# A change to a kernel

A Trainium2 kernel in Tile for eight cores. Each change is traced through the code before it is run; then its result is given, and at the end why.

## The inputs

From the reference program:

~~~python
D_MODEL = 1024
BATCH = 1
SEQ = 512
DEPTH = 1
D_CONV = 1024
CONV_K = 31
D_RNN = 1280
LRU_HEADS = 16
LRU_BLOCK = D_RNN // LRU_HEADS
LRU_CONV_K = 4
LRU_C = 8.0
D_FF = ((int(math.ceil(8 * D_MODEL / 3)) + 255) // 256) * 256
IN_SPLITS = (2 * D_CONV, D_RNN, D_RNN, D_MODEL, D_MODEL)
D_IN = sum(IN_SPLITS)
EPS = 1e-6
kernel_name = "hybrid_conformer_conv_rglru_gated_block"
_drawn_inputs = setup_float32
def setup_float32(seed: int = 0) -> dict:
    key = jax.random.key(0)
    ks = jax.random.split(key, 32)
    f32 = jnp.float32
    L = DEPTH
    def nrm(k, shape, fan_in, scale=1.0):
        return jax.random.normal(k, shape, f32) * (scale * fan_in ** -0.5)
    def small(k, shape, s=0.02):
        return jax.random.normal(k, shape, f32) * s
    x = jax.random.normal(ks[0], (BATCH, SEQ, D_MODEL), f32)
    a0 = jax.random.uniform(ks[16], (L, D_RNN), f32, 0.9, 0.999)
    lru_lambda = jnp.log(a0) - jnp.log1p(-a0)
    return {
        "x": x,
        "norm1_g": 1.0 + small(ks[1], (L, D_MODEL)),
        "w_in": nrm(ks[2], (L, D_MODEL, D_IN), D_MODEL),
        "b_in": small(ks[3], (L, D_IN)),
        "conv_dw_w": nrm(ks[4], (L, CONV_K, D_CONV), CONV_K),
        "conv_dw_b": small(ks[5], (L, D_CONV)),
        "conv_ln_g": 1.0 + small(ks[6], (L, D_CONV)),
        "conv_ln_b": small(ks[7], (L, D_CONV)),
        "conv_w_out": nrm(ks[8], (L, D_CONV, D_MODEL), D_CONV),
        "conv_b_out": small(ks[9], (L, D_MODEL)),
        "lru_conv_w": nrm(ks[10], (L, LRU_CONV_K, D_RNN), LRU_CONV_K),
        "lru_conv_b": small(ks[11], (L, D_RNN)),
        "lru_wa": nrm(ks[12], (L, LRU_HEADS, LRU_BLOCK, LRU_BLOCK), LRU_BLOCK),
        "lru_ba": small(ks[13], (L, D_RNN)),
        "lru_wx": nrm(ks[14], (L, LRU_HEADS, LRU_BLOCK, LRU_BLOCK), LRU_BLOCK),
        "lru_bx": small(ks[15], (L, D_RNN)),
        "lru_lambda": lru_lambda,
        "lru_w_out": nrm(ks[17], (L, D_RNN, D_MODEL), D_RNN),
        "w_mix_out": nrm(ks[18], (L, D_MODEL, D_MODEL), D_MODEL),
        "norm2_g": 1.0 + small(ks[19], (L, D_MODEL)),
        "ffn_w1": nrm(ks[20], (L, D_MODEL, D_FF), D_MODEL),
        "ffn_w3": nrm(ks[21], (L, D_MODEL, D_FF), D_MODEL),
        "ffn_w2": nrm(ks[22], (L, D_FF, D_MODEL), D_FF),
        "norm_f_g": 1.0 + small(ks[23], (D_MODEL,)),
    }
def setup_float32(seed=0):
    import zlib
    import numpy as np
    out = dict(_drawn_inputs(seed))
    spreads = {}
    factors = {'norm1_g': 5.179,
     'b_in': 2.971,
     'conv_dw_b': 16.362,
     'conv_ln_g': 40.078,
     'conv_ln_b': 42.212,
     'conv_b_out': 30.379,
     'lru_conv_b': 11.073,
     'lru_ba': 41.321,
     'lru_bx': 35.742,
     'norm2_g': 16.303,
     'norm_f_g': 24.489}
    for name, (base, spread) in spreads.items():
        noise = np.random.default_rng([zlib.crc32(name.encode()), seed]).standard_normal(out[name].shape)
        drawn = base * np.exp(spread * noise) if base else spread * noise
        out[name] = __import__('jax').numpy.asarray(drawn.astype(out[name].dtype))
    for name, factor in factors.items():
        out[name] = (out[name] * factor).astype(out[name].dtype)
    return out
def setup_inputs():
    return {k: jnp.asarray(v).astype(jnp.bfloat16) for k, v in setup_float32(0).items()}
~~~

## The kernel

This version passes the check below.

~~~python
from concourse import bass, mybir
from concourse.masks import make_identity
AF = mybir.ActivationFunctionType
ALU = mybir.AluOpType
E = mybir.EngineType
BF = mybir.dt.bfloat16
F32 = mybir.dt.float32
EIGHT = ("core_a", "core_b", "hbm")
GROUPS = [list(range(8))]
EPS = 1e-6
def input_shard_spec():
    return {
        "conv_dw_w": (None, None, EIGHT),
        "conv_dw_b": (None, EIGHT),
        "lru_conv_w": (None, None, EIGHT),
        "lru_conv_b": (None, EIGHT),
        "lru_wa": (None, EIGHT, None, None),
        "lru_wx": (None, EIGHT, None, None),
        "lru_ba": (None, EIGHT),
        "lru_bx": (None, EIGHT),
        "lru_lambda": (None, EIGHT),
        "ffn_w1": (None, None, EIGHT),
        "ffn_w3": (None, None, EIGHT),
        "ffn_w2": (None, EIGHT, None),
    }
def bc(ap, dim, n):
    a = ap.unsqueeze(dim)
    shape = list(a.shape)
    shape[dim] = n
    return a.broadcast_to(shape)
def kernel(tc, ins, outs):
    nc = tc.nc
    out = outs[0]
    from contextlib import ExitStack
    with ExitStack() as es:
        es.enter_context(nc.allow_low_precision("bf16 activations"))
        es.enter_context(nc.allow_non_contiguous_dma("weight slices"))
        es.enter_context(tc.manual_schedule(engines={E.PE, E.Activation, E.DVE, E.Pool}))
        P = es.enter_context(tc.sbuf_pool(name="sb", bufs=1))
        PS = es.enter_context(tc.psum_pool(name="ps", bufs=8))
        reuse = dict(hs="junk0", gel0="junk1", gel1="thg", snd_h0="s8a", snd_h1="s8b",
                     xc="x0", xg="a_sb", xn="T0", un="T1", ma="hT3", mb="hT4", squ="u2", sqx="hT6", x2r="hT7",
                     s1_0="x0", s1_1="x1", s1_2="x2", s3_0="hT0", s3_1="hT1", s3_2="hT2", sl_0="hT3", sl_1="hT4",
                     sl_2="s8a", fT0="a_sb", fT1="u2", fT2="s8b", snd_f0="T0", snd_f1="T1", snd_f2="A0",
                     jo="hT5", snd_o="hT1", th00="x0", th01="x1", th10="x2", th11="x3", tha="y0",
                     snd_g="y1", mw2="U", mw6="junk0", w1_0="w_gab")
        def sb(shape, dt, name):
            return P.tile(shape, dt, name=name, tag=reuse.get(name, name))
        def ps(shape=(128, 512), dt=F32):
            return PS.tile(list(shape), dt, name="ps", tag="ps")
        def mm(o, l, r, start, stop, **kw):
            nc.tensor.matmul(o, lhsT=l, rhs=r, start=start, stop=stop, skip_group_check=True, **kw)
        rcv_g = sb([128, 8, 2, 64], BF, "rcv_g")
        rcv_h = [sb([80, 8, 64], BF, f"rcv_h{h}") for h in range(2)]
        rcv_u = sb([128, 8, 64], BF, "rcv_u")
        rcv_x = [sb([128, 8, 2, 64], BF, f"rcv_x{i}") for i in range(4)]
        rcv_r = sb([128, 8, 64], F32, "rcv_r")
        NP = ((0, 256), (256, 128), (384, 128))
        rcv_f = [sb([128, 8, n], BF, f"rcv_f{i}") for i, (o, n) in enumerate(NP)]
        rcv_o = [sb([128, 8, 256], BF, f"rcv_o{i}") for i in range(2)]
        shared = [rcv_g, *rcv_h, rcv_u, *rcv_x, rcv_r, *rcv_f, *rcv_o]
        cc = es.enter_context(
            tc.collective(replica_groups=GROUPS, shared_outs=[t[:] for t in shared], sems=len(shared))
        )
        nsem = [0]
        def a2a(dst, src):
            s = cc.sems[nsem[0]]
            nsem[0] += 1
            inc = cc.remote_dma_broadcast_einops(dst, src, remote_sem=s, rearrange="R p S f -> S p R f")
            cc.wait_inc(s, inc, acquire=[dst])
        def ag(dst, src):
            s = cc.sems[nsem[0]]
            nsem[0] += 1
            inc = cc.remote_dma_broadcast_einops(dst, src, remote_sem=s, repeat="R p f -> S p R f")
            cc.wait_inc(s, inc, acquire=[dst])
        r1 = sb([8, 128], BF, "r1")
        nc.scalar.dma_start(out=r1[:], in_=ins["norm1_g"][0].rearrange("(k p) -> k p", p=128))
        rA = sb([14, 80], BF, "rA")
        rB = sb([6, 80], BF, "rB")
        rC = sb([34, 128], BF, "rC")
        rD = sb([26, 128], BF, "rD")
        x_sb = [sb([128, 1024], BF, f"x{i}") for i in range(4)]
        for i in range(4):
            nc.sync.dma_start(out=x_sb[i][:], in_=ins["x"][0, i * 128:(i + 1) * 128, :])
        nc.sync.dma_start(out=rA[4:12, :], in_=ins["lru_conv_w"][0].rearrange("k (h p) -> (k h) p", p=80))
        nc.sync.dma_start(out=rA[12:14, :], in_=ins["lru_conv_b"][0].rearrange("(h p) -> h p", p=80))
        pid = nc.sync.partition_id()
        b_in = ins["b_in"]
        for j, c in ((0, 2048), (2, 3328)):
            nc.sync.dma_start(out=rA[j:j + 2, :],
                              in_=b_in[0, bass.ds(pid * 160 + c, 160)].rearrange("(h p) -> h p", p=80))
        epst = sb([128, 1], F32, "epst")
        nc.gpsimd.memset(epst[:], EPS)
        ident = sb([128, 128], BF, "ident")
        make_identity(nc, ident[:])
        U = sb([128, 4, 540], BF, "U")
        nc.gpsimd.memset(U[:, :, 0:32], 0.0)
        zp = [sb([80, 515], BF, f"zp{h}") for h in range(2)]
        for h in range(2):
            nc.gpsimd.memset(zp[h][:, 0:3], 0.0)
        W4 = sb([128, 4, 8], F32, "W4")
        nc.gpsimd.memset(W4[:], 0.0)
        for o, n in ((4, "lru_lambda"), (0, "lru_ba"), (2, "lru_bx")):
            nc.gpsimd.dma_start(out=rB[o:o + 2, :], in_=ins[n][0].rearrange("(h p) -> h p", p=80))
        nc.gpsimd.dma_start(out=rC[0:31, :], in_=ins["conv_dw_w"][0])
        nc.gpsimd.dma_start(out=rC[31:32, :], in_=ins["conv_dw_b"][:, :])
        wab = [sb([80, 2, 80], BF, n) for n in ("lwa", "lwx")]
        for t, n in zip(wab, ("lru_wa", "lru_wx")):
            nc.gpsimd.dma_start(out=t[:], in_=ins[n][0].rearrange("h i j -> i h j"))
        w_in = ins["w_in"][0].rearrange("(k p) c -> p k c", p=128)
        def win(off, per, name, pieces):
            t = sb([128, 8, per], BF, name)
            n = 8 // pieces
            for i in range(pieces):
                nc.sync.dma_start(out=t[:, i * n:(i + 1) * n, :],
                                  in_=w_in[:, i * n:(i + 1) * n, bass.ds(pid * per + off, per)])
            return t
        w_rx = win(2048, 160, "w_rx", 2)
        w_a = win(0, 128, "w_a", 2)
        for j, c in ((32, 0), (33, 1024)):
            nc.sync.dma_start(out=rC[j:j + 1, :], in_=b_in[:, bass.ds(pid * 128 + c, 128)])
        w_g = win(1024, 128, "w_g", 2)
        w_rg = win(3328, 160, "w_rg", 2)
        nc.sync.dma_start(out=rD[0:2, :], in_=b_in[0, bass.ds(pid * 256 + 4608, 256)].rearrange("(b p) -> b p", p=128))
        w_gab = win(4608, 256, "w_gab", 2)
        x_own = sb([64, 1024], BF, "x_own")
        nc.sync.dma_start(out=x_own[:], in_=ins["x"][0, bass.ds(pid * 64, 64), :])
        lw = sb([80, 16, 1024], BF, "lw")
        lwv = ins["lru_w_out"][0].rearrange("(r h p) c -> p h r c", p=80, h=2)
        for h in range(2):
            for i in range(2):
                nc.sync.dma_start(out=lw[:, h * 8 + i * 4:h * 8 + i * 4 + 4, :], in_=lwv[:, h, i * 4:(i + 1) * 4, :])
        bout = sb([1, 1024], BF, "bout")
        nc.sync.dma_start(out=bout[:], in_=ins["conv_b_out"][:, :])
        cw = sb([128, 8, 1024], BF, "cw")
        cwv = ins["conv_w_out"][0].rearrange("(k p) c -> p k c", p=128)
        for i in range(4):
            nc.sync.dma_start(out=cw[:, i * 2:(i + 1) * 2, :], in_=cwv[:, i * 2:(i + 1) * 2, :])
        mwv = ins["w_mix_out"][0].rearrange("(k p) c -> p k c", p=128)
        mwk = [None] * 8
        def load_mix(k, n):
            t = sb([128, n, 1024], BF, f"mw{k}")
            nc.sync.dma_start(out=t[:], in_=mwv[:, k:k + n, :])
            for i in range(n):
                mwk[k + i] = t[:, i, :]
        load_mix(0, 1)
        load_mix(1, 1)
        warm = sb([128, 1], F32, "warm")
        nc.scalar.activation(out=warm[:], in_=epst[:], func=AF.Sqrt)
        ones = sb([128, 128], BF, "ones")
        nc.vector.memset(ones[:], 1.0)
        pairs = sb([128, 128], F32, "pairs")
        sdel = sb([128, 32], BF, "sdel")
        nc.vector.tensor_tensor(out=sdel[:], in0=ident[:, 0:32], in1=ident[:, 32:64], op=ALU.add)
        for j in (2, 3):
            nc.vector.tensor_tensor(out=sdel[:], in0=sdel[:], in1=ident[:, j * 32:(j + 1) * 32], op=ALU.add)
        for a in range(2):
            nc.vector.tensor_tensor(out=pairs[:, a * 64:(a + 1) * 64], in0=ident[:, 0:64], in1=ident[:, 64:128],
                                    op=ALU.add)
        def turn(rows, n, w, name):
            t = ps((w, n), BF)
            nc.tensor.transpose(t[:], rows[:], ident[:n, :n])
            c = sb([w, n], F32, name)
            nc.vector.tensor_copy(out=c[:], in_=t[:])
            return c
        ss = [sb([128, 1], F32, f"ss{i}") for i in range(4)]
        rs = [sb([128, 1], F32, f"rs{i}") for i in range(4)]
        dg = [sb([128, 128], BF, f"dg{i}") for i in range(4)]
        junk = [sb([128, 1024], BF, f"junk{i}") for i in range(2)]
        def sq_act(i):
            nc.scalar.activation(out=junk[0][:], in_=x_sb[i][:], func=AF.Square, accum_out=ss[i][:])
        def sq_dve(i):
            nc.vector.scalar_tensor_tensor(out=junk[1][:], in0=x_sb[i][:], scalar=1.0, in1=x_sb[i][:],
                                           op0=ALU.mult, op1=ALU.mult, accum_out=ss[i][:])
        def rsq(i):
            nc.scalar.activation(out=ss[i][:], in_=ss[i][:], func=AF.Sqrt, scale=1.0 / 1024, bias=epst[:])
            nc.vector.reciprocal(out=rs[i][:], in_=ss[i][:])
            nc.vector.tensor_scalar(out=dg[i][:], in0=ident[:], scalar1=rs[i][:], scalar2=None, op0=ALU.mult)
        hT = [sb([128, 512], BF, f"hT{k}") for k in range(8)]
        def turn_x(half):
            tk = [ps() for _ in range(4)]
            for i in range(2):
                for k in range(8):
                    c = k % 2 * 256 + i * 128
                    mm(tk[k // 2][:, c:c + 128], x_sb[half * 2 + i][:, k * 128:(k + 1) * 128],
                       dg[half * 2 + i][:], i == 0 and k % 2 == 0, True)
            return [tk[k // 2][:, k % 2 * 256:k % 2 * 256 + 256] for k in range(8)]
        def evac_x(half, tk):
            for k in range(8):
                o = hT[k][:, half * 256:half * 256 + 256]
                if k % 2 == 0:
                    nc.scalar.activation(out=o, in_=tk[k], func=AF.Copy, scale=g1[:, k:k + 1])
                else:
                    nc.vector.tensor_scalar(out=o, in0=tk[k], scalar1=g1[:, k:k + 1], scalar2=None,
                                            op0=ALU.mult)
        def proj(w, c0, m, t=None, ks=range(8), ts=slice(0, 512)):
            t = ps() if t is None else t
            for k in ks:
                mm(t[:m, 0:ts.stop - ts.start], w[:, k, c0:c0 + m], hT[k][:, ts], k == 0, k == 7)
            return t
        sq_act(0)
        sq_dve(1)
        rsq(0)
        rsq(1)
        sq_act(2)
        g1 = turn(r1, 8, 128, "g1")
        cA = turn(rA, 14, 80, "cA")
        tkA = turn_x(0)
        sq_dve(3)
        rsq(2)
        rsq(3)
        evac_x(0, tkA)
        d4 = sb([80, 8, 80], BF, "d4")
        nc.gpsimd.tensor_tensor(out=d4[:], in0=bc(ident[:80, :80], 1, 8), in1=bc(cA[:, 4:12], 2, 80), op=ALU.mult)
        for o, n in ((2, "conv_ln_g"), (10, "conv_ln_b"), (18, "norm2_g")):
            nc.gpsimd.dma_start(out=rD[o:o + 8, :], in_=ins[n][0].rearrange("(k p) -> k p", p=128))
        half = (slice(0, 256), slice(256, 512))
        trx = [[ps(), ps()], None]
        for k in range(4):
            for h in range(2):
                proj(w_rx, h * 80, 80, trx[0][h], (k,), half[0])
        tkB = turn_x(1)
        evac_x(1, tkB)
        for k in range(4, 8):
            for h in range(2):
                proj(w_rx, h * 80, 80, trx[0][h], (k,), half[0])
        trx[1] = [ps(), ps()]
        for k in range(8):
            for h in range(2):
                proj(w_rx, h * 80, 80, trx[1][h], (k,), half[1])
        for q in range(2):
            nc.scalar.activation(out=zp[0][:, 3 + q * 256:259 + q * 256], in_=trx[q][0][:80, 0:256], func=AF.Identity,
                                 bias=cA[:, 0:1])
            nc.vector.tensor_scalar(out=zp[1][:, 3 + q * 256:259 + q * 256], in0=trx[q][1][:80, 0:256],
                                    scalar1=cA[:, 1:2], scalar2=None, op0=ALU.add)
        cB = turn(rB, 6, 80, "cB")
        ta = proj(w_a, 0, 128, None, range(0, 3))
        hb = sb([80, 4], F32, "hb")
        nc.vector.tensor_scalar(out=hb[:], in0=cB[:, 0:4], scalar1=0.5, scalar2=None, op0=ALU.mult)
        sp4 = sb([80, 2], F32, "sp4")
        t1 = sb([80, 2], F32, "t1")
        t2 = sb([80, 2], F32, "t2")
        lam = cB[:, 4:6]
        nc.vector.tensor_scalar(out=t1[:], in0=lam, scalar1=-1.0, scalar2=None, op0=ALU.mult)
        nc.vector.tensor_tensor(out=t1[:], in0=t1[:], in1=lam, op=ALU.min)
        nc.vector.tensor_scalar(out=t2[:], in0=lam, scalar1=-1.0, scalar2=0.0, op0=ALU.mult, op1=ALU.max)
        nc.scalar.activation(out=t1[:], in_=t1[:], func=AF.Exp)
        nc.scalar.activation(out=t1[:], in_=t1[:], func=AF.Ln, bias=1.0)
        xb = [sb([80, 512], BF, f"xb{h}") for h in range(2)]
        for h in range(2):
            t = ps()
            for k in range(4):
                mm(t[:80, :], d4[:, 2 * k + h, :], zp[h][:, k:k + 512], k == 0, k == 3)
            nc.vector.tensor_scalar(out=xb[h][:], in0=t[:80, :], scalar1=cA[:, 12 + h:13 + h], scalar2=None,
                                    op0=ALU.add)
        nc.vector.tensor_tensor(out=sp4[:], in0=t1[:], in1=t2[:], op=ALU.add)
        nc.vector.tensor_scalar(out=sp4[:], in0=sp4[:], scalar1=4.0, scalar2=None, op0=ALU.mult)
        cC = turn(rC, 34, 128, "cC")
        for g in range(4):
            for j in range(4):
                n = 8 if j < 3 else 7
                src = cC[32 * g:32 * (g + 1), (2 - j) % 4:31:4]
                nc.gpsimd.tensor_scalar(out=W4[32 * j:32 * (j + 1), g, 8 - n:8], in0=src[:, 0:n],
                                        scalar1=0.5, scalar2=None, op0=ALU.mult)
        cL = sb([128, 4, 8, 32], BF, "cL")
        nc.gpsimd.tensor_tensor(
            out=cL[:].rearrange("p g i c -> p (g i) c"),
            in0=bc(sdel[:], 1, 32),
            in1=bc(W4[:].rearrange("p g i -> p (g i)"), 2, 32),
            op=ALU.mult,
        )
        hbg = sb([128, 1], F32, "hbg")
        nc.vector.tensor_scalar(out=hbg[:], in0=cC[:, 33:34], scalar1=0.5, scalar2=None, op0=ALU.mult)
        th = [[sb([80, 512], F32, f"th{h}{gi}") for gi in range(2)] for h in range(2)]
        y = [sb([80, 512], F32, f"y{h}") for h in range(2)]
        T = [sb([80, 512], F32, f"T{h}") for h in range(2)]
        A = [sb([80, 512], F32, f"A{h}") for h in range(2)]
        A2 = [sb([80, 512], F32, f"A2{h}") for h in range(2)]
        V = T
        IX = [th[h][1] for h in range(2)]
        def gates(h):
            for gi in range(2):
                t = ps()
                mm(t[:80, :], wab[gi][:, h, :], xb[h][:], True, True)
                nc.scalar.activation(out=th[h][gi][:], in_=t[:80, :], func=AF.Tanh, scale=0.5,
                                     bias=hb[:, 2 * gi + h:2 * gi + h + 1])
        def decay(h):
            nc.scalar.activation(out=T[h][:], in_=y[h][:], func=AF.Tanh)
            nc.scalar.activation(out=A2[h][:], in_=y[h][:], func=AF.Exp, scale=-2.0)
            nc.scalar.activation(out=A[h][:], in_=y[h][:], func=AF.Exp, scale=-1.0)
        def y_of(h):
            nc.vector.tensor_scalar(out=y[h][:], in0=th[h][0][:], scalar1=1.0, scalar2=sp4[:, h:h + 1], op0=ALU.add,
                                    op1=ALU.mult)
        def ix_of(h):
            nc.vector.scalar_tensor_tensor(out=IX[h][:], in0=th[h][1][:], scalar=1.0, in1=xb[h][:], op0=ALU.add,
                                           op1=ALU.mult)
        def v_of(h):
            nc.vector.scalar_tensor_tensor(out=V[h][:], in0=A2[h][:], scalar=1.0, in1=T[h][:], op0=ALU.add,
                                           op1=ALU.mult)
        gates(0)
        y_of(0)
        proj(w_a, 0, 128, ta, range(3, 8))
        decay(0)
        gates(1)
        y_of(1)
        ix_of(0)
        a_sb = sb([128, 512], BF, "a_sb")
        nc.vector.tensor_scalar(out=a_sb[:], in0=ta[:], scalar1=cC[:, 32:33], scalar2=None, op0=ALU.add)
        tg = proj(w_g, 0, 128)
        thg = sb([128, 512], BF, "thg")
        nc.scalar.activation(out=thg[:], in_=tg[:], func=AF.Tanh, scale=0.5, bias=hbg[:])
        decay(1)
        v_of(0)
        u2 = sb([128, 512], BF, "u2")
        nc.vector.scalar_tensor_tensor(out=u2[:], in0=thg[:], scalar=1.0, in1=a_sb[:], op0=ALU.add, op1=ALU.mult)
        for g in range(4):
            for j in range(4):
                o = U[32 * j:32 * (j + 1), g, 28 + j:540]
                i_ = u2[32 * g:32 * (g + 1), 0:512 - j]
                (nc.gpsimd if j == 3 else nc.vector).tensor_copy(out=o, in_=i_)
        ix_of(1)
        v_of(1)
        for h in range(2):
            nc.scalar.activation(out=V[h][:], in_=V[h][:], func=AF.Sqrt, scale=0.25)
        hs = sb([80, 2, 512], BF, "hs")
        for h in range(2):
            nc.vector.tensor_tensor(out=IX[h][:], in0=IX[h][:], in1=V[h][:], op=ALU.mult)
            nc.vector.tensor_tensor_scan(out=hs[:, h, :], data0=A[h][:], data1=IX[h][:], initial=0.0,
                                         op0=ALU.mult, op1=ALU.add)
        trg = [proj(w_rg, 0, 80)]
        cD = turn(rD, 26, 128, "cD")
        hbd = sb([128, 2], F32, "hbd")
        nc.vector.tensor_scalar(out=hbd[:], in0=cD[:, 0:2], scalar1=0.5, scalar2=None, op0=ALU.mult)
        tcv = ps()
        for i in range(8):
            for g in range(4):
                mm(tcv[32 * g:32 * (g + 1), :], cL[:, g, i, :], U[:, g, 4 * i:4 * i + 512], i == 0, i == 7,
                   tile_position=(0, 32 * g))
        load_mix(2, 2)
        snd_u = sb([128, 512], BF, "snd_u")
        nc.scalar.activation(out=snd_u[:], in_=tcv[:], func=AF.Identity, bias=cC[:, 31:32])
        a2a(rcv_u[:], snd_u[:].rearrange("p (s t) -> p s t", s=8))
        trg.append(proj(w_rg, 80, 80))
        for h in range(2):
            gel = sb([80, 512], BF, f"gel{h}")
            nc.scalar.activation(out=gel[:], in_=trg[h][:80, :], func=AF.Gelu_apprx_tanh, bias=cA[:, 2 + h:3 + h])
            snd_h = sb([80, 512], BF, f"snd_h{h}")
            nc.vector.tensor_tensor(out=snd_h[:], in0=hs[:, h, :], in1=gel[:], op=ALU.mult)
            a2a(rcv_h[h][:], snd_h[:].rearrange("p (s t) -> p s t", s=8))
        load_mix(4, 2)
        load_mix(6, 2)
        snd_g = sb([128, 8, 2, 64], BF, "snd_g")
        tha = sb([128, 2, 512], BF, "tha")
        def gate_out(gi):
            t = proj(w_gab, gi * 128, 128)
            nc.scalar.activation(out=tha[:, gi, :], in_=t[:], func=AF.Tanh, scale=0.5, bias=hbd[:, gi:gi + 1])
            nc.vector.tensor_scalar(out=snd_g[:, :, gi, :], in0=tha[:, gi, :].rearrange("p (s t) -> p s t", s=8),
                                    scalar1=0.5, scalar2=0.5, op0=ALU.mult, op1=ALU.add)
        gate_out(0)
        f2 = lambda t: t[:].rearrange("p s h t -> p s (h t)")
        gate = rcv_g[:].rearrange("p r b t -> p (r b) t")
        squ = sb([128, 8, 64], BF, "squ")
        nc.scalar.activation(out=squ[:], in_=rcv_u[:], func=AF.Square)
        ps_mu = ps()
        for r in range(8):
            mm(ps_mu[:, 0:64], ones[:], rcv_u[:, r, :], r == 0, r == 7)
        ps_sq = ps()
        for r in range(8):
            mm(ps_sq[:, 0:64], ones[:], squ[:, r, :], r == 0, r == 7)
        ps_b = ps()
        def lru_out(h):
            for r in range(8):
                for c in range(8):
                    mm(ps_b[:, c * 64:(c + 1) * 64], lw[:, h * 8 + r, c * 128:(c + 1) * 128], rcv_h[h][:, r, :],
                       h == 0 and r == 0 and c == 0, h == 1 and r == 7)
        mu = sb([128, 64], F32, "mu")
        nc.vector.tensor_scalar(out=mu[:], in0=ps_mu[:, 0:64], scalar1=1.0 / 1024, scalar2=None, op0=ALU.mult)
        xc = sb([128, 8, 64], BF, "xc")
        nc.vector.tensor_tensor(out=xc[:], in0=rcv_u[:], in1=bc(mu[:], 1, 8), op=ALU.subtract)
        var = sb([128, 64], F32, "var")
        nc.vector.tensor_tensor(out=mu[:], in0=mu[:], in1=mu[:], op=ALU.mult)
        nc.vector.scalar_tensor_tensor(out=var[:], in0=ps_sq[:, 0:64], scalar=1.0 / 1024, in1=mu[:], op0=ALU.mult,
                                       op1=ALU.subtract)
        nc.vector.tensor_scalar(out=var[:], in0=var[:], scalar1=0.0, scalar2=None, op0=ALU.max)
        nc.scalar.activation(out=var[:], in_=var[:], func=AF.Sqrt, bias=epst[:])
        gate_out(1)
        a2a(f2(rcv_g), f2(snd_g))
        nc.scalar.activation(out=warm[:], in_=epst[:], func=AF.Silu)
        xg = sb([128, 8, 64], BF, "xg")
        nc.vector.tensor_tensor(out=xg[:], in0=xc[:], in1=bc(cD[:, 2:10], 2, 64), op=ALU.mult)
        rv = sb([128, 64], F32, "rv")
        nc.vector.reciprocal(out=rv[:], in_=var[:])
        xn = sb([128, 8, 64], BF, "xn")
        un = sb([128, 8, 64], BF, "un")
        for q in range(2):
            k4 = slice(4 * q, 4 * q + 4)
            nc.vector.tensor_tensor(out=xn[:, k4, :], in0=xg[:, k4, :], in1=bc(rv[:], 1, 4), op=ALU.mult)
            nc.vector.tensor_tensor(out=xn[:, k4, :], in0=xn[:, k4, :], in1=bc(cD[:, 10 + 4 * q:14 + 4 * q], 2, 64),
                                    op=ALU.add)
            nc.scalar.activation(out=un[:, k4, :], in_=xn[:, k4, :], func=AF.Silu)
        FT = ((0, 128), (128, 128), (256, 96))
        w1k, w3k = [], []
        for i in range(2):
            for lst, n, nm in ((w1k, "ffn_w1", "w1"), (w3k, "ffn_w3", "w3")):
                v = ins[n][0].rearrange("(k p) c -> p k c", p=128)
                t = sb([128, 4, 352], BF, f"{nm}_{i}")
                nc.sync.dma_start(out=t[:], in_=v[:, i * 4:(i + 1) * 4, :])
                lst += [t[:, k, :] for k in range(4)]
        w2 = [sb([n, 1024], BF, f"w2_{i}") for i, (o, n) in enumerate(FT)]
        for t, (o, n) in zip(w2, FT):
            nc.sync.dma_start(out=t[:], in_=ins["ffn_w2"][0, o:o + n, :])
        gF = sb([128, 512], BF, "gF")
        for h in range(2):
            nc.sync.dma_start(
                out=gF[h * 64:(h + 1) * 64, :],
                in_=bc(ins["norm_f_g"][h * 512:(h + 1) * 512], 0, 64),
            )
        v3 = lambda t: t[:].rearrange("p (c t) -> p c t", c=8)
        lru_out(0)
        lru_out(1)
        mb = sb([128, 8, 64], BF, "mb")
        nc.vector.tensor_tensor(out=mb[:], in0=v3(ps_b), in1=gate[:, 8:16, :], op=ALU.mult)
        ps_a = ps()
        for c in range(8):
            mm(ps_a[:, c * 64:(c + 1) * 64], bout[:, c * 128:(c + 1) * 128], ones[0:1, 0:64], c == 0, False)
        for q in range(2):
            for k in range(4 * q, 4 * q + 4):
                for c in range(8):
                    mm(ps_a[:, c * 64:(c + 1) * 64], cw[:, k, c * 128:(c + 1) * 128], un[:, k, :], False, k == 7)
        ma = sb([128, 8, 64], BF, "ma")
        for q in range(2):
            k4 = slice(4 * q, 4 * q + 4)
            nc.vector.tensor_tensor(out=ma[:, k4, :], in0=v3(ps_a)[:, k4, :], in1=gate[:, k4, :], op=ALU.mult)
            nc.vector.tensor_tensor(out=ma[:, k4, :], in0=ma[:, k4, :], in1=mb[:, k4, :], op=ALU.add)
        ps_x = [ps() for _ in range(4)]
        for c in range(8):
            mm(ps_x[c // 2][:, c % 2 * 64:c % 2 * 64 + 64], x_own[:, c * 128:(c + 1) * 128], ident[:64, :64], c % 2 == 0,
               False)
        snd_x = [sb([128, 2, 64], BF, f"snd_x{i}") for i in range(4)]
        sqx = sb([128, 8, 64], BF, "sqx")
        for i in range(4):
            for c in range(2):
                for k in range(8):
                    mm(ps_x[i][:, c * 64:(c + 1) * 64], mwk[k][:, (2 * i + c) * 128:(2 * i + c + 1) * 128], ma[:, k, :],
                       False, k == 7)
            xq = ps_x[i][:, 0:128].rearrange("p (c t) -> p c t", c=2)
            nc.vector.tensor_tensor(out=snd_x[i][:], in0=xq, in1=bc(cD[:, 18 + 2 * i:20 + 2 * i], 2, 64), op=ALU.mult)
            ag(rcv_x[i][:].rearrange("p r c t -> p r (c t)"), snd_x[i][:].rearrange("p c t -> p (c t)"))
            nc.scalar.activation(out=sqx[:, 2 * i:2 * i + 2, :], in_=xq, func=AF.Square)
        x2r = sb([128, 8, 64], BF, "x2r")
        ps_v = ps()
        for r in range(8):
            mm(ps_v[:, 0:64], ones[:], sqx[:, r, :], r == 0, r == 7)
        rstd = sb([128, 64], F32, "rstd")
        nc.scalar.activation(out=rstd[:], in_=ps_v[:, 0:64], func=AF.Sqrt, scale=1.0 / 1024, bias=epst[:])
        nc.vector.reciprocal(out=rstd[:], in_=rstd[:])
        ag(rcv_r[:], rstd[:])
        for i in range(4):
            nc.scalar.copy(out=x2r[:, 2 * i:2 * i + 2, :], in_=ps_x[i][:, 0:128].rearrange("p (c t) -> p c t", c=2))
        nc.scalar.activation(out=warm[:], in_=epst[:], func=AF.Silu)
        rB_ = rcv_r[:].rearrange("p r t -> p (r t)")
        up = [[ps(), ps()] for _ in FT]
        def ffn_up(fi, cs):
            o, n = FT[fi]
            for w, t in zip((w1k, w3k), up[fi]):
                for c in cs:
                    mm(t[:n, :].rearrange("p (r t) -> p r t", r=8), w[c][:, o:o + n], rcv_x[c // 2][:, :, c % 2, :],
                       c == 0, c == 7)
        for i in range(3):
            for fi in range(3):
                ffn_up(fi, (2 * i, 2 * i + 1))
        fT = []
        for fi, (o, n) in enumerate(FT):
            ffn_up(fi, (6, 7))
            s1 = sb([n, 512], F32, f"s1_{fi}")
            s3 = sb([n, 512], BF, f"s3_{fi}")
            f = sb([n, 512], BF, f"fT{fi}")
            nc.vector.tensor_tensor(out=s1[:], in0=up[fi][0][:n, :], in1=rB_[:n, :], op=ALU.mult)
            sl = sb([n, 512], BF, f"sl_{fi}")
            nc.scalar.activation(out=sl[:], in_=s1[:], func=AF.Silu)
            nc.vector.tensor_tensor(out=s3[:], in0=up[fi][1][:n, :], in1=rB_[:n, :], op=ALU.mult)
            nc.vector.tensor_tensor(out=f[:], in0=sl[:], in1=s3[:], op=ALU.mult)
            fT.append(f)
        nc.scalar.activation(out=warm[:], in_=epst[:], func=AF.Sqrt)
        ps_o = [ps() for _ in NP]
        for (co, cn), t in zip(NP, ps_o):
            for h in range(2):
                for q in range(co // 128, (co + cn) // 128):
                    mm(t[64 * h:64 * (h + 1), q * 128 - co:q * 128 - co + 128], x2r[:, 4 * h + q, :], ident[:],
                       q * 128 == co, False, tile_position=(0, 64 * h))
        for nn, (co, cn) in enumerate(NP):
            sf = sb([128, 8, cn], BF, f"snd_f{nn}")
            per = 512 // cn
            tn = [ps() for _ in range(8 // per)]
            for fi in range(3):
                for s in range(8):
                    for h in range(2):
                        mm(tn[s // per][64 * h:64 * (h + 1), (s % per) * cn:(s % per + 1) * cn],
                           fT[fi][:, s * 64:(s + 1) * 64], w2[fi][:, h * 512 + co:h * 512 + co + cn],
                           fi == 0 and s % per == 0, fi == 2, tile_position=(0, 64 * h))
            for j, t in enumerate(tn):
                o = sf[:, per * j:per * j + per, :]
                i_ = t[:].rearrange("p (b c) -> p b c", b=per)
                if j % 2 == 0:
                    nc.scalar.copy(out=o, in_=i_)
                else:
                    nc.vector.tensor_copy(out=o, in_=i_)
            a2a(rcv_f[nn][:], sf[:])
        ps_p = ps()
        jo = sb([128, 512], BF, "jo")
        so = [sb([128, 1], F32, f"so{i}") for i in range(len(NP))]
        for nn, (co, cn) in enumerate(NP):
            for r in range(8):
                mm(ps_o[nn][:, 0:cn], ident[:], rcv_f[nn][:, r, :], False, r == 7)
            nc.scalar.activation(out=jo[:, co:co + cn], in_=ps_o[nn][:, 0:cn], func=AF.Square, accum_out=so[nn][:])
        for nn in range(len(NP)):
            mm(ps_p[:, 0:1], pairs[:], so[nn][:], nn == 0, nn == len(NP) - 1)
        ro = sb([128, 1], F32, "ro")
        nc.scalar.activation(out=ro[:], in_=ps_p[:, 0:1], func=AF.Sqrt, scale=1.0 / 1024, bias=epst[:])
        nc.vector.reciprocal(out=ro[:], in_=ro[:])
        snd_o = sb([128, 512], BF, "snd_o")
        ov = out[0].rearrange("(r t) c -> t r c", t=64)
        for q in range(2):
            cs = slice(q * 256, q * 256 + 256)
            for (co, cn), t in zip(NP, ps_o):
                if q * 256 <= co < q * 256 + 256:
                    nc.vector.scalar_tensor_tensor(out=snd_o[:, co:co + cn], in0=t[:, 0:cn], scalar=ro[:],
                                                   in1=gF[:, co:co + cn], op0=ALU.mult, op1=ALU.mult)
            ag(rcv_o[q][:], snd_o[:, cs])
            for h in range(2):
                eng = nc.sync if h == 0 else nc.scalar
                eng.dma_start(out=ov[:, :, h * 512 + q * 256:h * 512 + q * 256 + 256],
                              in_=rcv_o[q][64 * h:64 * (h + 1), :, :])
~~~

## The check

Each version is built for the chip and then run in the instruction-level simulator with its race detector on. The run must end, and the outputs must be finite and agree with the reference within bounds. A version can fail by a data race, a semaphore race, a deadlock, NaN or inf, wrong values, a read of memory that it has not written, or a refusal by the build. The simulator fills memory that was never written with NaN and refuses most reads of bytes that still belong to an earlier tile. Tile gives a tile its slot at its first write; tiles of one tag take their slots in the order in which the code first writes them, while other ready work may be reordered; a deadlock over slots is found when the kernel is built.

## Change 1, to the kernel above

~~~diff
--- before.py
+++ after.py
@@ -35,15 +35,15 @@
     with ExitStack() as es:
         es.enter_context(nc.allow_low_precision("bf16 activations"))
         es.enter_context(nc.allow_non_contiguous_dma("weight slices"))
-        es.enter_context(tc.manual_schedule(engines={E.PE, E.Activation, E.DVE, E.Pool}))
+        es.enter_context(tc.manual_schedule(engines={E.PE, E.Activation, E.DVE, E.Pool, E.SP}))
         P = es.enter_context(tc.sbuf_pool(name="sb", bufs=1))
         PS = es.enter_context(tc.psum_pool(name="ps", bufs=8))
         reuse = dict(hs="junk0", gel0="junk1", gel1="thg", snd_h0="s8a", snd_h1="s8b",
                      xc="x0", xg="a_sb", xn="T0", un="T1", ma="hT3", mb="hT4", squ="u2", sqx="hT6", x2r="hT7",
                      s1_0="x0", s1_1="x1", s1_2="x2", s3_0="hT0", s3_1="hT1", s3_2="hT2", sl_0="hT3", sl_1="hT4",
-                     sl_2="s8a", fT0="a_sb", fT1="u2", fT2="s8b", snd_f0="T0", snd_f1="T1", snd_f2="A0",
-                     jo="hT5", snd_o="hT1", th00="x0", th01="x1", th10="x2", th11="x3", tha="y0",
-                     snd_g="y1", mw2="U", mw6="junk0", w1_0="w_gab")
+                     sl_2="s8a", fT0="a_sb", fT1="u2", fT2="s8b", snd_f0="T0", snd_f1="T1", snd_f2="A0", snd_f3="A1",
+                     snd_o0="hT5", snd_o1="hT6", jo0="A20", jo1="A21", th00="x0", th01="x1", th10="x2", th11="x3", tha="y0",
+                     snd_g="y1", mw2="junk0", w1_0="w_gab")
         def sb(shape, dt, name):
             return P.tile(shape, dt, name=name, tag=reuse.get(name, name))
         def ps(shape=(128, 512), dt=F32):
@@ -55,9 +55,9 @@
         rcv_u = sb([128, 8, 64], BF, "rcv_u")
         rcv_x = [sb([128, 8, 2, 64], BF, f"rcv_x{i}") for i in range(4)]
         rcv_r = sb([128, 8, 64], F32, "rcv_r")
-        NP = ((0, 256), (256, 128), (384, 128))
-        rcv_f = [sb([128, 8, n], BF, f"rcv_f{i}") for i, (o, n) in enumerate(NP)]
-        rcv_o = [sb([128, 8, 256], BF, f"rcv_o{i}") for i in range(2)]
+        NJ = 4
+        rcv_f = [sb([128, 1024], BF, f"rcv_f{j}") for j in range(NJ)]
+        rcv_o = [sb([128, 1024], BF, f"rcv_o{j}") for j in range(NJ)]
         shared = [rcv_g, *rcv_h, rcv_u, *rcv_x, rcv_r, *rcv_f, *rcv_o]
         cc = es.enter_context(
             tc.collective(replica_groups=GROUPS, shared_outs=[t[:] for t in shared], sems=len(shared))
@@ -149,14 +149,16 @@
         nc.scalar.activation(out=warm[:], in_=epst[:], func=AF.Sqrt)
         ones = sb([128, 128], BF, "ones")
         nc.vector.memset(ones[:], 1.0)
-        pairs = sb([128, 128], F32, "pairs")
+        quad = sb([128, 128], F32, "quad")
         sdel = sb([128, 32], BF, "sdel")
         nc.vector.tensor_tensor(out=sdel[:], in0=ident[:, 0:32], in1=ident[:, 32:64], op=ALU.add)
         for j in (2, 3):
             nc.vector.tensor_tensor(out=sdel[:], in0=sdel[:], in1=ident[:, j * 32:(j + 1) * 32], op=ALU.add)
-        for a in range(2):
-            nc.vector.tensor_tensor(out=pairs[:, a * 64:(a + 1) * 64], in0=ident[:, 0:64], in1=ident[:, 64:128],
-                                    op=ALU.add)
+        sel = sb([128, 32], BF, "sel")
+        nc.vector.memset(sel[:, 16:32], 0.0)
+        nc.vector.tensor_tensor(out=sel[:, 0:16], in0=sdel[:, 0:16], in1=sdel[:, 16:32], op=ALU.add)
+        for q in range(4):
+            nc.vector.tensor_copy(out=quad[:, q * 32:(q + 1) * 32], in_=sdel[:])
         def turn(rows, n, w, name):
             t = ps((w, n), BF)
             nc.tensor.transpose(t[:], rows[:], ident[:n, :n])
@@ -198,43 +200,35 @@
             for k in ks:
                 mm(t[:m, 0:ts.stop - ts.start], w[:, k, c0:c0 + m], hT[k][:, ts], k == 0, k == 7)
             return t
+        g1 = turn(r1, 8, 128, "g1")
         sq_act(0)
         sq_dve(1)
         rsq(0)
         rsq(1)
         sq_act(2)
-        g1 = turn(r1, 8, 128, "g1")
-        cA = turn(rA, 14, 80, "cA")
         tkA = turn_x(0)
         sq_dve(3)
         rsq(2)
         rsq(3)
         evac_x(0, tkA)
+        tkB = turn_x(1)
+        evac_x(1, tkB)
+        cA = turn(rA, 14, 80, "cA")
         d4 = sb([80, 8, 80], BF, "d4")
         nc.gpsimd.tensor_tensor(out=d4[:], in0=bc(ident[:80, :80], 1, 8), in1=bc(cA[:, 4:12], 2, 80), op=ALU.mult)
         for o, n in ((2, "conv_ln_g"), (10, "conv_ln_b"), (18, "norm2_g")):
             nc.gpsimd.dma_start(out=rD[o:o + 8, :], in_=ins[n][0].rearrange("(k p) -> k p", p=128))
         half = (slice(0, 256), slice(256, 512))
         trx = [[ps(), ps()], None]
-        for k in range(4):
-            for h in range(2):
-                proj(w_rx, h * 80, 80, trx[0][h], (k,), half[0])
-        tkB = turn_x(1)
-        evac_x(1, tkB)
-        for k in range(4, 8):
+        for k in range(8):
             for h in range(2):
                 proj(w_rx, h * 80, 80, trx[0][h], (k,), half[0])
         trx[1] = [ps(), ps()]
         for k in range(8):
             for h in range(2):
                 proj(w_rx, h * 80, 80, trx[1][h], (k,), half[1])
-        for q in range(2):
-            nc.scalar.activation(out=zp[0][:, 3 + q * 256:259 + q * 256], in_=trx[q][0][:80, 0:256], func=AF.Identity,
-                                 bias=cA[:, 0:1])
-            nc.vector.tensor_scalar(out=zp[1][:, 3 + q * 256:259 + q * 256], in0=trx[q][1][:80, 0:256],
-                                    scalar1=cA[:, 1:2], scalar2=None, op0=ALU.add)
         cB = turn(rB, 6, 80, "cB")
-        ta = proj(w_a, 0, 128, None, range(0, 3))
+        ta = proj(w_a, 0, 128, None, range(0, 2))
         hb = sb([80, 4], F32, "hb")
         nc.vector.tensor_scalar(out=hb[:], in0=cB[:, 0:4], scalar1=0.5, scalar2=None, op0=ALU.mult)
         sp4 = sb([80, 2], F32, "sp4")
@@ -244,8 +238,15 @@
         nc.vector.tensor_scalar(out=t1[:], in0=lam, scalar1=-1.0, scalar2=None, op0=ALU.mult)
         nc.vector.tensor_tensor(out=t1[:], in0=t1[:], in1=lam, op=ALU.min)
         nc.vector.tensor_scalar(out=t2[:], in0=lam, scalar1=-1.0, scalar2=0.0, op0=ALU.mult, op1=ALU.max)
+        nc.scalar.activation(out=warm[:], in_=epst[:], func=AF.Ln)
+        for q in range(2):
+            nc.scalar.activation(out=zp[0][:, 3 + q * 256:259 + q * 256], in_=trx[q][0][:80, 0:256], func=AF.Identity,
+                                 bias=cA[:, 0:1])
+            nc.vector.tensor_scalar(out=zp[1][:, 3 + q * 256:259 + q * 256], in0=trx[q][1][:80, 0:256],
+                                    scalar1=cA[:, 1:2], scalar2=None, op0=ALU.add)
         nc.scalar.activation(out=t1[:], in_=t1[:], func=AF.Exp)
         nc.scalar.activation(out=t1[:], in_=t1[:], func=AF.Ln, bias=1.0)
+        nc.scalar.activation(out=warm[:], in_=epst[:], func=AF.Tanh)
         xb = [sb([80, 512], BF, f"xb{h}") for h in range(2)]
         for h in range(2):
             t = ps()
@@ -299,11 +300,12 @@
                                            op1=ALU.mult)
         gates(0)
         y_of(0)
-        proj(w_a, 0, 128, ta, range(3, 8))
+        proj(w_a, 0, 128, ta, range(2, 8))
         decay(0)
+        ix_of(0)
         gates(1)
         y_of(1)
-        ix_of(0)
+        ix_of(1)
         a_sb = sb([128, 512], BF, "a_sb")
         nc.vector.tensor_scalar(out=a_sb[:], in0=ta[:], scalar1=cC[:, 32:33], scalar2=None, op0=ALU.add)
         tg = proj(w_g, 0, 128)
@@ -318,7 +320,6 @@
                 o = U[32 * j:32 * (j + 1), g, 28 + j:540]
                 i_ = u2[32 * g:32 * (g + 1), 0:512 - j]
                 (nc.gpsimd if j == 3 else nc.vector).tensor_copy(out=o, in_=i_)
-        ix_of(1)
         v_of(1)
         for h in range(2):
             nc.scalar.activation(out=V[h][:], in_=V[h][:], func=AF.Sqrt, scale=0.25)
@@ -327,7 +328,7 @@
             nc.vector.tensor_tensor(out=IX[h][:], in0=IX[h][:], in1=V[h][:], op=ALU.mult)
             nc.vector.tensor_tensor_scan(out=hs[:, h, :], data0=A[h][:], data1=IX[h][:], initial=0.0,
                                          op0=ALU.mult, op1=ALU.add)
-        trg = [proj(w_rg, 0, 80)]
+        trg = [proj(w_rg, 0, 80), proj(w_rg, 80, 80)]
         cD = turn(rD, 26, 128, "cD")
         hbd = sb([128, 2], F32, "hbd")
         nc.vector.tensor_scalar(out=hbd[:], in0=cD[:, 0:2], scalar1=0.5, scalar2=None, op0=ALU.mult)
@@ -336,19 +337,17 @@
             for g in range(4):
                 mm(tcv[32 * g:32 * (g + 1), :], cL[:, g, i, :], U[:, g, 4 * i:4 * i + 512], i == 0, i == 7,
                    tile_position=(0, 32 * g))
-        load_mix(2, 2)
         snd_u = sb([128, 512], BF, "snd_u")
         nc.scalar.activation(out=snd_u[:], in_=tcv[:], func=AF.Identity, bias=cC[:, 31:32])
         a2a(rcv_u[:], snd_u[:].rearrange("p (s t) -> p s t", s=8))
-        trg.append(proj(w_rg, 80, 80))
         for h in range(2):
             gel = sb([80, 512], BF, f"gel{h}")
             nc.scalar.activation(out=gel[:], in_=trg[h][:80, :], func=AF.Gelu_apprx_tanh, bias=cA[:, 2 + h:3 + h])
             snd_h = sb([80, 512], BF, f"snd_h{h}")
             nc.vector.tensor_tensor(out=snd_h[:], in0=hs[:, h, :], in1=gel[:], op=ALU.mult)
             a2a(rcv_h[h][:], snd_h[:].rearrange("p (s t) -> p s t", s=8))
-        load_mix(4, 2)
-        load_mix(6, 2)
+        for k in (2, 4, 6):
+            load_mix(k, 2)
         snd_g = sb([128, 8, 2, 64], BF, "snd_g")
         tha = sb([128, 2, 512], BF, "tha")
         def gate_out(gi):
@@ -383,13 +382,13 @@
                                        op1=ALU.subtract)
         nc.vector.tensor_scalar(out=var[:], in0=var[:], scalar1=0.0, scalar2=None, op0=ALU.max)
         nc.scalar.activation(out=var[:], in_=var[:], func=AF.Sqrt, bias=epst[:])
-        gate_out(1)
-        a2a(f2(rcv_g), f2(snd_g))
         nc.scalar.activation(out=warm[:], in_=epst[:], func=AF.Silu)
         xg = sb([128, 8, 64], BF, "xg")
         nc.vector.tensor_tensor(out=xg[:], in0=xc[:], in1=bc(cD[:, 2:10], 2, 64), op=ALU.mult)
         rv = sb([128, 64], F32, "rv")
         nc.vector.reciprocal(out=rv[:], in_=var[:])
+        gate_out(1)
+        a2a(f2(rcv_g), f2(snd_g))
         xn = sb([128, 8, 64], BF, "xn")
         un = sb([128, 8, 64], BF, "un")
         for q in range(2):
@@ -409,11 +408,11 @@
         w2 = [sb([n, 1024], BF, f"w2_{i}") for i, (o, n) in enumerate(FT)]
         for t, (o, n) in zip(w2, FT):
             nc.sync.dma_start(out=t[:], in_=ins["ffn_w2"][0, o:o + n, :])
-        gF = sb([128, 512], BF, "gF")
-        for h in range(2):
+        gF = sb([128, 256], BF, "gF")
+        for q in range(4):
             nc.sync.dma_start(
-                out=gF[h * 64:(h + 1) * 64, :],
-                in_=bc(ins["norm_f_g"][h * 512:(h + 1) * 512], 0, 64),
+                out=gF[q * 32:(q + 1) * 32, :],
+                in_=bc(ins["norm_f_g"][q * 256:(q + 1) * 256], 0, 32),
             )
         v3 = lambda t: t[:].rearrange("p (c t) -> p c t", c=8)
         lru_out(0)
@@ -458,6 +457,14 @@
         for i in range(4):
             nc.scalar.copy(out=x2r[:, 2 * i:2 * i + 2, :], in_=ps_x[i][:, 0:128].rearrange("p (c t) -> p c t", c=2))
         nc.scalar.activation(out=warm[:], in_=epst[:], func=AF.Silu)
+        ps_o = [ps(), ps()]
+        def residual():
+            for j in range(NJ):
+                for q in range(4):
+                    for c in range(2):
+                        o = j % 2 * 256 + c * 128
+                        mm(ps_o[j // 2][32 * q:32 * q + 16, o:o + 128], x2r[:, 2 * q + c, j * 16:(j + 1) * 16],
+                           ident[:], j % 2 == 0 and c == 0, False, tile_position=(0, 32 * q))
         rB_ = rcv_r[:].rearrange("p r t -> p (r t)")
         up = [[ps(), ps()] for _ in FT]
         def ffn_up(fi, cs):
@@ -469,6 +476,7 @@
         for i in range(3):
             for fi in range(3):
                 ffn_up(fi, (2 * i, 2 * i + 1))
+        residual()
         fT = []
         for fi, (o, n) in enumerate(FT):
             ffn_up(fi, (6, 7))
@@ -479,55 +487,61 @@
             sl = sb([n, 512], BF, f"sl_{fi}")
             nc.scalar.activation(out=sl[:], in_=s1[:], func=AF.Silu)
             nc.vector.tensor_tensor(out=s3[:], in0=up[fi][1][:n, :], in1=rB_[:n, :], op=ALU.mult)
-            nc.vector.tensor_tensor(out=f[:], in0=sl[:], in1=s3[:], op=ALU.mult)
+            sjt = lambda t: t[:].rearrange("k (s j t) -> k j s t", s=8, j=NJ)
+            nc.vector.tensor_tensor(out=f[:].rearrange("k (j s t) -> k j s t", s=8, j=NJ), in0=sjt(sl), in1=sjt(s3),
+                                    op=ALU.mult)
             fT.append(f)
         nc.scalar.activation(out=warm[:], in_=epst[:], func=AF.Sqrt)
-        ps_o = [ps() for _ in NP]
-        for (co, cn), t in zip(NP, ps_o):
-            for h in range(2):
-                for q in range(co // 128, (co + cn) // 128):
-                    mm(t[64 * h:64 * (h + 1), q * 128 - co:q * 128 - co + 128], x2r[:, 4 * h + q, :], ident[:],
-                       q * 128 == co, False, tile_position=(0, 64 * h))
-        for nn, (co, cn) in enumerate(NP):
-            sf = sb([128, 8, cn], BF, f"snd_f{nn}")
-            per = 512 // cn
-            tn = [ps() for _ in range(8 // per)]
-            for fi in range(3):
-                for s in range(8):
-                    for h in range(2):
-                        mm(tn[s // per][64 * h:64 * (h + 1), (s % per) * cn:(s % per + 1) * cn],
-                           fT[fi][:, s * 64:(s + 1) * 64], w2[fi][:, h * 512 + co:h * 512 + co + cn],
-                           fi == 0 and s % per == 0, fi == 2, tile_position=(0, 64 * h))
-            for j, t in enumerate(tn):
-                o = sf[:, per * j:per * j + per, :]
-                i_ = t[:].rearrange("p (b c) -> p b c", b=per)
-                if j % 2 == 0:
-                    nc.scalar.copy(out=o, in_=i_)
-                else:
-                    nc.vector.tensor_copy(out=o, in_=i_)
-            a2a(rcv_f[nn][:], sf[:])
-        ps_p = ps()
-        jo = sb([128, 512], BF, "jo")
-        so = [sb([128, 1], F32, f"so{i}") for i in range(len(NP))]
-        for nn, (co, cn) in enumerate(NP):
-            for r in range(8):
-                mm(ps_o[nn][:, 0:cn], ident[:], rcv_f[nn][:, r, :], False, r == 7)
-            nc.scalar.activation(out=jo[:, co:co + cn], in_=ps_o[nn][:, 0:cn], func=AF.Square, accum_out=so[nn][:])
-        for nn in range(len(NP)):
-            mm(ps_p[:, 0:1], pairs[:], so[nn][:], nn == 0, nn == len(NP) - 1)
-        ro = sb([128, 1], F32, "ro")
-        nc.scalar.activation(out=ro[:], in_=ps_p[:, 0:1], func=AF.Sqrt, scale=1.0 / 1024, bias=epst[:])
-        nc.vector.reciprocal(out=ro[:], in_=ro[:])
-        snd_o = sb([128, 512], BF, "snd_o")
-        ov = out[0].rearrange("(r t) c -> t r c", t=64)
-        for q in range(2):
-            cs = slice(q * 256, q * 256 + 256)
-            for (co, cn), t in zip(NP, ps_o):
-                if q * 256 <= co < q * 256 + 256:
-                    nc.vector.scalar_tensor_tensor(out=snd_o[:, co:co + cn], in0=t[:, 0:cn], scalar=ro[:],
-                                                   in1=gF[:, co:co + cn], op0=ALU.mult, op1=ALU.mult)
-            ag(rcv_o[q][:], snd_o[:, cs])
-            for h in range(2):
-                eng = nc.sync if h == 0 else nc.scalar
-                eng.dma_start(out=ov[:, :, h * 512 + q * 256:h * 512 + q * 256 + 256],
-                              in_=rcv_o[q][64 * h:64 * (h + 1), :, :])
+        down = {}
+        def ffn_down(j, fis):
+            if j not in down:
+                down[j] = [ps(), ps()]
+            for fi in fis:
+                w = fT[fi][:, j * 128:(j + 1) * 128]
+                for h in range(2):
+                    mm(down[j][h][:], w, w2[fi][:, h * 512:(h + 1) * 512], fi == 0, fi == 2)
+        def scatter(j):
+            sf = sb([128, 1024], BF, f"snd_f{j}")
+            nc.scalar.copy(out=sf[:, 0:512], in_=down[j][0][:])
+            nc.vector.tensor_copy(out=sf[:, 512:1024], in_=down[j][1][:])
+            s = cc.sems[nsem[0]]
+            nsem[0] += 1
+            inc = cc.remote_dma_broadcast_einops(rcv_f[j][:], sf[:], remote_sem=s, rearrange="R (S p) f -> S (R p) f")
+            cc.wait_inc(s, inc, acquire=[rcv_f[j][:]])
+        ov = out[0].rearrange("(r j t) c -> j r t c", r=8, j=NJ)
+        def finish(j):
+            po = ps_o[j // 2][:, j % 2 * 256:j % 2 * 256 + 256]
+            for q in range(4):
+                mm(po[32 * q:32 * q + 32], sel[:], rcv_f[j][:, q * 256:(q + 1) * 256], False, True,
+                   tile_position=(0, 32 * q))
+            jo = sb([128, 256], BF, f"jo{j % 2}")
+            so = sb([128, 1], F32, f"so{j}")
+            nc.scalar.activation(out=jo[:], in_=po, func=AF.Square, accum_out=so[:])
+            pp = ps()
+            mm(pp[:, 0:1], quad[:], so[:], True, True)
+            ro = sb([128, 1], F32, f"ro{j}")
+            nc.scalar.activation(out=ro[:], in_=pp[:, 0:1], func=AF.Sqrt, scale=1.0 / 1024, bias=epst[:])
+            nc.vector.reciprocal(out=ro[:], in_=ro[:])
+            so_ = sb([128, 256], BF, f"snd_o{j % 2}")
+            nc.vector.scalar_tensor_tensor(out=so_[:], in0=po, scalar=ro[:], in1=gF[:], op0=ALU.mult, op1=ALU.mult)
+            s = cc.sems[nsem[0]]
+            nsem[0] += 1
+            inc = 0
+            for q in range(4):
+                inc += cc.remote_dma_broadcast_einops(rcv_o[j][:, q * 256:(q + 1) * 256], so_[32 * q:32 * q + 16, :],
+                                                      remote_sem=s, repeat="R t f -> S (R t) f")
+            cc.wait_inc(s, inc, acquire=[rcv_o[j][:]])
+            nc.sync.dma_start(out=ov[j], in_=rcv_o[j][:])
+        ffn_down(0, (0, 1))
+        ffn_down(1, (0,))
+        ffn_down(0, (2,))
+        scatter(0)
+        ffn_down(1, (1, 2))
+        scatter(1)
+        ffn_down(2, (0, 1, 2))
+        scatter(2)
+        finish(0)
+        ffn_down(3, (0, 1, 2))
+        scatter(3)
+        for j in range(1, NJ):
+            finish(j)
~~~

### Trace

1. Hunks in order.
- `manual_schedule` gains `E.SP`. `reuse` moves mw2 to `junk0`, gives mw6 its own tag, puts snd_f3 on `A1`, snd_o0/1 on `hT5`/`hT6`, jo0/1 on `A20`/`A21`.
- `rcv_f` and `rcv_o` become four [128,1024] tiles each.
- `pairs` becomes `quad`; `sel` [128,32] is new.
- g1 moves up, cA down; turn_x(1) precedes all of trx; the zp writes move below a Ln warm; ta splits 2+6.
- `ix_of` moves earlier; trg is projected in one place; load_mix(2,4,6) goes after the snd_h loop; gate_out(1) moves later.
- gF becomes [128,256].
- `residual()` writes two `ps_o` banks; f is stored (j s t).
- The tail becomes ffn_down, scatter and finish over four token groups.

2. Does SP in code order close a cycle? Each SP write must follow the last readers of its slot. mw2 follows `junk0` and hs; hs is last read by `in0=hs[:, h, :]` at h=1, directly above `load_mix(k, 2)`. w1_0 follows w_gab, last read by gate_out(1), still above the w1 loads. Output stores follow `wait_inc`. Code order satisfies every SP dependency shown. The helpers' issuing engine is not printed.

3. Other tags. T0: T[0], xn, snd_f0. T1: T[1], un, snd_f1. A0 and A1 are last read by the scans. A20 and A21 are last read in `v_of`. hT6: sqx is read into ps_v before snd_o1. hT5 ends with gate_out(1). snd_o0 is rewritten at j=2, after finish(0) has emitted its sends. No first write precedes a reader of the older tile.

4. Space: mw6 adds 4096 bytes, snd_f0 shrinks T0 from 4096 to 2048, gF loses 512, sel adds 64. The rcv groups keep 8192 each. Growth is about 1.6 KB, and the listed tags come to roughly 189,000 bytes against about 208 KiB. It fits.

5. PSUM slots early. turn_x(0) takes 4, turn_x(1) 4, and g1 is already evacuated. Then trx 4, cB 1 and ta 1 make 6. The zp writes on ScalarE and VectorE depend on trx and cA only, both earlier in code. ta starts at k=0 and resumes at k=2 with start false; its bank is held throughout, so no other group clears its bits. trg 2, cD 1, tcv 1 also fit.

6. Moved arithmetic. `ix_of(0)` needs th01 and xb0, both produced before gates(1). `ix_of(1)` follows gates(1), and y_of reads th[h][0], not IX. The Ln and Tanh warms write only `warm`. Ln of 1e-6 is finite.

7. PSUM slots late. ps_x holds 4 until the x2r copies, which depend on no later PE work. up then takes 6 and `residual()` 2, exactly 8. up is freed by the s1 and s3 reads, which come before `ffn_down(0, (0, 1))`. Then ps_o 2 plus down[0] and down[1] 4 plus pp 1 stay within 8. No slot cycle.

8. f layout. sjt views have free dims [4,8,16], steps 16, 64, 1. The scalar-operand page names tensor_tensor's form as three 3-D patterns, and the Trainium skill (SBUF) carries the partition count separately, so three free dims are legal. f column j·128+s·16+t holds token s·64+j·16+t. j=0: columns 0–127; j=3: 384–511, tokens s·64+48 and up.

9. ffn_down: K is 128, 128, 96; output [128,512] is one bank; start at fi=0, stop at fi=2. The interleave of j=0 and j=1 uses different banks. sf row s·16+t goes to destination S=s, partition R·16+t. rcv_f[j] is 8·16=128 rows, fully covered.

10. residual. For j=0, q=0, c=0: rows 0–15, columns 0–127, start true; c=1: columns 128–255, start false. q=3: rows 96–111, own start. j=1: columns 256–511 without start. By the Trainium skill (PSUM), a start clears the bits of bank × quadrant; each quadrant is started once before its other writes, so nothing is lost. Channels 256q+128c match x2r chunk 2q+c, tokens 16j on.

11. What of rows 16–31 in each quadrant? residual never writes them, and ScalarE reads all 128 rows of po. `po[32 * q:32 * q + 32]` with `sel` writes all 32 rows, zeros from `sel[:, 16:32]`. If bits are per element, the cleared bits give an overwrite with 0. The Trainium skill (PSUM) says bits are set per quadrant × column, so on the chip zero is added to old bytes there. Do those reach the output? quad[p,m]=1 only where p%32 equals m%32, so rows 0–15 sum rows 0–15 alone, and only `so_[32 * q:32 * q + 16, :]` is sent. Finite leftovers are harmless; a NaN would spread as 0·NaN. Each bank has by then held finite full-height results, such as tcv, ps_x or ps_a, but whether the simulator counts the accumulate as a stale read is not printed. This stays a residual risk.

12. sel: sdel[p,i]=1 for p%32=i; adding the halves gives p%16=i. With p=R·16+t this sums over R per token. quad is copied from the finished sdel. gF rows 32q to 32q+31 hold channels 256q on, all four groups loaded.

13. Bank sharing: finish(1) writes the bank whose columns 0–255 finish(0) reads on ScalarE and VectorE. These are accesses to one tile, and Tile serializes same-bank accesses of different engines. pp has its own bank. Operands: in0 PSUM, in1 SBUF, one PSUM input; legal.

14. Semaphores: 1+2+1+4+1+4+4=17 shared tiles; calls use u, h0, h1, g, x four, r, f four, o four, also 17. rcv_o[j] has four broadcasts on one semaphore with the sum awaited, so a partial set cannot satisfy the wait. Destination columns q·256 are disjoint.

15. Output: `ov[j]` is [8,16,1024] and `rcv_o[j][:]` is [128,1024]. Element counts and order agree (R·16+t), and r, t cannot merge in DRAM. Whether dma_start wants equal shapes is not printed; earlier transfers all match in shape. Removed names `pairs`, `NP` and the old ps_o have no remaining use.

16. Weighing: no certain fault was met. Doubtful are the split shape in the output DMA (H), the partition-moving einops, and rows 16–31 of ps_o (G or E). The riskiest new access is the full 128-row read of po, closed by the 32-column `sel` matmul that writes those rows first. The forecast is a pass.

Verdict before the run: it passes the check (chance of passing: 70 in 100).

### Result

The version read memory that it had not written, or went out of bounds.

~~~text
concourse.bass_interp.WorkerFailure: Worker process crashed during simulation: 1 (exit code 1), 2 (exit code 1), 3 (exit code 1), 5 (exit code 1), 6 (exit code 1), 7 (exit code 1), 8 (exit code 1)
Worker 1 raised RuntimeError: Attempt to read data for psum tensor ps_996 (id: 40) accessed memory that's potentially conflicting with
- ps_585 (line 50, id: 29)
- ps_881 (line 50, id: 37)
~~~

## Trying a fix

Step 11 found this as the risk of rows 16-31 in each quadrant. ps_996 is likely a `ps_o` tile; ps_585 and ps_881 are likely earlier owners of that bank, whose bytes the accumulating `sel` matmul reads. The rows need a defined value before the `sel` matmul adds onto them.

~~~diff
--- before.py
+++ after.py
@@ -460,4 +460,6 @@
         ps_o = [ps(), ps()]
         def residual():
+            for t in ps_o:
+                nc.vector.memset(t[:], 0.0)
             for j in range(NJ):
                 for q in range(4):
~~~

Both banks are zeroed over all 128 rows and 512 columns before the residual matmuls. A start clears bits, not data, so rows 16-31 hold this tile's zeros, whether `sel` adds or overwrites. The first write stays after the six `up` tiles, and the older banks are freed by earlier reads, so no slot cycle appears. The crash may have hidden a fault in the regrouped sends or the output layout; the traced index arithmetic agrees. Chance of passing: 85 in 100.

The patched version passed the check.

The pass confirms that defined rows 16–31 end the refused read; the patched version was not run on a chip. The patch cures the fault: `sel` now adds to this tile's zeros. All of the change stays, but `residual()` now also waits for two VectorE memsets of `ps_o`. The run does not prove which tiles `ps_585` and `ps_881` are.

## Why change 1 failed

The Trainium skill (PSUM) decides the case: a matmul sets the written-bits of its columns on every partition of the quadrant, so a later one without a start accumulates onto the inactive rows too. Before the change, the matmuls that opened `ps_o` wrote `64 * h:64 * (h + 1)`, whole quadrants, so no stale row was left.

On a chip (not run), stale finite rows gain zero from `sel[:, 16:32]`. `quad` keeps them out of rows 0–15, and only `so_[32 * q:32 * q + 16, :]` is sent. Finite leftovers do no harm; a NaN or inf would spread through 0·NaN in the `quad` matmul.

The trace in hindsight. Step 11 stood on the fault: it quoted the per-quadrant rule and saw that zero is added to old bytes. It then weighed mainly whether those bytes reach the output and left the stale read as "a residual risk". The stated check already refuses most reads of an earlier tile's bytes, so `32 * q + 16` against `32 * q + 32`, with start False and the per-quadrant rule, sufficed to foresee this refusal.

Step 16 contradicted it, saying the `sel` matmul "writes those rows first"; under the quadrant rule that matmul is itself the reader.

Step 15's shape doubt and step 16's einops doubt concern lines that the patched version keeps, so neither is a fault for the check. The changes that step 4 lists sum to 4096 − 2048 − 512 + 64 = 1600 bytes, before the four added one-column tiles (one `so`, three `ro`); its 189,000 total was not shown.

To carry over. When a change narrows the matmul that opens a PSUM group below a 32-partition quadrant, check whether a later matmul without a start covers more rows of that quadrant in the same columns: on trn2 it accumulates onto whatever those rows hold, which is an earlier tile's data or never-written bytes unless the new tile's rows were filled first.
